# A change to a kernel

A Trainium2 kernel in raw Bass. Each change is traced through the code before it is run; then its result is given, and at the end why.

## The inputs

From the reference program:

~~~python
D_MODEL = 1024
BATCH = 1
SEQ = 256
DEPTH = 2
HEAD_DIM = 64
QBLOCK = 128
ROPE_THETA = 10000.0
PLE_DIM = 256
LN_EPS = 1e-5
RMS_EPS = 1e-6
NEG = -1e30
BIG = 1e30
A_HEADS = 8
IDX_HEADS = 8
IDX_DIM = 64
DSA_TOPK_MAX = 256
B_HEADS = 8
CMP_LEN = 32
CMP_STRIDE = 16
SEL_LEN = 32
SEL_BLOCKS_MAX = 8
WINDOW = 512
C_HEADS = 16
FORGET_BIAS_INIT = 3.0
N_EXPERTS = 64
TOP_K = 8
N_GROUPS = 8
TOPK_GROUPS = 4
D_EXPERT = 256
ROUTED_SCALE = 2.5
EXPERT_BLOCK = 256
N_EVEN = (DEPTH + 1) // 2
N_ODD = DEPTH // 2
ALPHA = (2.0 * DEPTH) ** 0.25
BETA = (8.0 * DEPTH) ** -0.25
MIX_A = A_HEADS * HEAD_DIM
MIX_B = B_HEADS * HEAD_DIM
MIX_EVEN = MIX_A + MIX_B
MIX_ODD = C_HEADS * HEAD_DIM
EVEN_SPLITS = (MIX_A, HEAD_DIM, HEAD_DIM, IDX_HEADS * IDX_DIM, IDX_DIM, IDX_HEADS, MIX_B, 6 * HEAD_DIM, 3 * B_HEADS)
EVEN_COLS = sum(EVEN_SPLITS)
ODD_SPLITS = (MIX_ODD, MIX_ODD, MIX_ODD, C_HEADS)
ODD_COLS = sum(ODD_SPLITS)
kernel_name = 'hybrid_dsa_nsa_fox_moe_trunk'
~~~

The reference program's inputs, by name, type and shape:

~~~text
x: float32 [1, 256, 1024]
p: float32 [2, 1, 256, 256]
ev_w_in: float32 [1, 1024, 2144]
ev_b_gate: float32 [1, 24]
ev_cmp_pos_k: float32 [1, 32, 64]
ev_cmp_w1_k: float32 [1, 2048, 64]
ev_cmp_w2_k: float32 [1, 64, 64]
ev_cmp_pos_v: float32 [1, 32, 64]
ev_cmp_w1_v: float32 [1, 2048, 64]
ev_cmp_w2_v: float32 [1, 64, 64]
ev_w_o: float32 [1, 1024, 1024]
od_w_in: float32 [1, 1024, 3088]
od_b_f: float32 [1, 16]
od_w_o: float32 [1, 1024, 1024]
ln1_g: float32 [2, 1024]
ln1_b: float32 [2, 1024]
ln2_g: float32 [2, 1024]
ln2_b: float32 [2, 1024]
router_w: float32 [2, 1024, 64]
router_bias: float32 [2, 64]
exp_w1: float32 [2, 64, 1024, 256]
exp_w3: float32 [2, 64, 1024, 256]
exp_w2: float32 [2, 64, 256, 1024]
sh_w1: float32 [2, 1024, 256]
sh_w3: float32 [2, 1024, 256]
sh_w2: float32 [2, 256, 1024]
ple_w_gate: float32 [2, 1024, 1024]
ple_w_proj: float32 [2, 256, 1024]
ple_norm_g: float32 [2, 1024]
~~~

## The kernel

This version passes the check below. Parts that the changes do not touch are left out, as marked.

~~~python
from contextlib import ExitStack
import numpy as np
import concourse.bass as bass
from concourse import mybir
ALU = mybir.AluOpType
ACT = mybir.ActivationFunctionType
F32 = mybir.dt.float32
F32R = mybir.dt.float32r
BF16 = mybir.dt.bfloat16
AX_X = mybir.AxisListType.X
P = 128
D = 1024
DC = D // P
SEQ = 256
NT = SEQ // P
DEPTH = 2
# ... lines 17 to 22 left out
ALPHA = (2.0 * DEPTH) ** 0.25
# ... lines 24 to 32 left out
NE = 64
# ... lines 34 to 38 left out
QA, KA, VA, QI, KI, WI, QB, KC, VC, KS, VS, KW, VW, GB = (
    0, 512, 576, 640, 1152, 1216, 1224, 1736, 1800, 1864, 1928, 1992, 2056, 2120)
EVEN_COLS = 2144
ODD_COLS = 3 * D + FOX_HEADS
SLOTS = 64
PAIRS = NE // 2
OCTETS = NE // 8
OSLOT = 8 * SLOTS
TILE_SLOTS = SLOTS // NT
RING = 4
SLOT = 6144
# ... lines 50 to 55 stand in the diff
IN_ORDER_FROM = 8
SHARED_AT = (EMBED_AT + 1, EMBED_AT + 2, EMBED_AT + 4, EMBED_AT + 5)
def home(e):
    return EARLY_HOMES[e] if e < len(EARLY_HOMES) else CYCLE[e % len(CYCLE)]
# ... lines 60 to 66 stand in the diff
C_COS = C_TRI + 2 * SEQ
C_SIN = C_COS + NT * 32
C_CCOS = C_SIN + NT * 32
# ... lines 70 to 76 left out
C_PART = C_IOTA + TILE_SLOTS + 1
# ... lines 78 to 80 left out
def constant_table():
# ... lines 82 to 112 left out
    t[:, C_IOTA:C_IOTA + TILE_SLOTS + 1] = np.arange(TILE_SLOTS + 1)
    return t
def build_trunk(nc, a, out):
    with ExitStack() as ctx:
# ... lines 117 to 119 left out
        def sem(name):
            if name not in sems:
                sems[name] = ctx.enter_context(nc.semaphore(name))
            return sems[name]
        ps = ctx.enter_context(nc.psum_tensor("ps", [P, 8, 512], F32))
        ring = sb("ring", RING, SLOT)
        const = sb("const", C_END)
        x_tok = sb("x_tok", NT, D)
        xT = sb("xT", DC, SEQ)
        proj = sb("proj", NT, EVEN_COLS)
        proj_at = nc.sbuf_base - NT * EVEN_COLS * 4
        qkT = sb("qkT", 17, SEQ)
# ... lines 132 to 146 stand in the diff
        o_tok = sb("o_tok", NT, D)
        gb_row = sb("gb_row", 2, D)
        router_w = sb("router_w", DC, NE)
        router_b = sb("router_b", NE)
# ... lines 151 to 156 left out
        gates = sb("gates", NT, NE)
# ... lines 158 to 163 left out
        y_acc = o_tok
# ... lines 165 to 167 left out
        selected_bf = (qkT[:, 16, P:P + P // 2].bitcast(BF16), selbias[:, 0, P:SEQ].bitcast(BF16))
# ... lines 169 to 172 left out
        v_fox = proj[:, :, :].rearrange("p t n -> p (t n)")[:, 0:NT * D].rearrange("p (t n) -> p t n", t=NT)
# ... lines 174 to 177 left out
        aug_q = proj_flat[:, NT * D:NT * D + 4 * SEQ].bitcast(BF16).rearrange("p (h n) -> p h n", h=8)
# ... lines 179 to 185 left out
        shared_w1 = qkT[:, 0:DC, :]
        shared_w3 = pT[:, :, :].rearrange("p a n -> p (a n)").rearrange("p (c f) -> p c f", c=DC)
        selbias_flat = selbias[:, :, :].rearrange("p t n -> p (t n)")
        shared_w2 = ((small[:, 0:PIECE], small[:, PIECE:D]), (selbias_flat, tmp_o))
        extra_w3 = proj_flat[:, NT * D:2 * NT * D].rearrange("p (c f) -> p c f", c=DC)
        extra_w1 = x_tok[:, :, :].rearrange("p t n -> p (t n)").rearrange("p (c f) -> p c f", c=DC)
        roped_flat = roped[:, :, :].rearrange("p t n -> p (t n)")
        extra_w2 = ((roped_flat[:, 2944:2944 + PIECE], roped_flat[:, 2944 + PIECE:2944 + D]),
                    (h_silu_all, router_w[:, :, :].rearrange("p c n -> p (c n)")))
# ... lines 195 to 200 stand in the diff
        gate_parts = rows[:, 494:497]
        gate_rest = rows[:, 136:136 + NT * NE].rearrange("p (t e) -> p t e", t=NT)
        chosen = roped[:, 1, 0:128].rearrange("p (t n) -> p t n", t=NT)
# ... lines 204 to 240 left out
        proj_pieces = {
            0: [(512, 1024), (1024, 1536), (1536, 2048), (2048, EVEN_COLS), (0, 512)],
            1: [(3 * D, ODD_COLS)] + [(c, c + PIECE) for c in range(0, 3 * D, PIECE)],
# ... lines 244 to 246 left out
        for L in range(DEPTH):
# ... lines 248 to 255 left out
            for e in range(NE):
                items.append(("expert", ("exp_down", L, e)))
            static_item([((0, 2 * D), (2, D), a["ple_w_proj"][L].rearrange("(p c) n -> p c n", c=2))], ("ple_mm", L, 0))
            for n in range(2):
                static_item([piece_by_head(a["ple_w_gate"][L], n * PIECE, (n + 1) * PIECE)], ("ple_mm", L, 1 + n))
        def release_value(rel):
# ... lines 262 to 265 left out
                return sem(f"wo_mm{L}"), 2 * (NT - 1) + n + 1
            if what == "exp_down":
                return sem("exp_down"), L * PAIRS + n // 2 + 1
# ... lines 269 to 275 stand in the diff
                loaded[k] = lin_total[k % RING]
                continue
            gate_place, at, down_place = home(e), home(e), down_home(e)
            gate_total[gate_place] += 16
            lin_total[at] += 16
# ... lines 281 to 287 stand in the diff
        def wait_item(eng, k):
            eng.wait_ge(w_loaded[k % RING], loaded[k])
        UP_N = DC * FE
        DOWN0 = 2 * UP_N
        def ffn_views(slot):
            w1 = ring[:, slot, 0:UP_N].rearrange("p (c f) -> p c f", c=DC)
            w3 = ring[:, slot, UP_N:2 * UP_N].rearrange("p (c f) -> p c f", c=DC)
            w2 = ring[:, slot, DOWN0:DOWN0 + 2 * D].rearrange("p (c n) -> p c n", c=2)
            return w1, w3, w2
        def by_f(h, t):
            return h.rearrange("p (f n) -> p f n", f=2)[:, :, t * P:(t + 1) * P]
        y_last = qkT[:, 2:4, :].rearrange("p a n -> p (a n)")
# ... lines 300 to 304 left out
        def rope_views(t, src, n, dst):
            to = o_tok if src == QA else roped
# ... lines 307 to 310 left out
            return (proj[:, t, src:src + n * HD].rearrange("p (n h k) -> p n h k", n=n, h=2),
                    to[:, t, dst * HD:(dst + n) * HD].rearrange("p (n h k) -> p n h k", n=n, h=2),
                    const[:, C_COS + 32 * t:C_COS + 32 * t + 32], const[:, C_SIN + 32 * t:C_SIN + 32 * t + 32])
        def rope(eng, step, src, dst, cs, sn, tmp, rows_=P):
# ... lines 315 to 343 left out
        def part_bank(t, half, part):
            return LAST_BANK[t] + half if part == 0 else LAST_BANK[0] + 1
        @block.sync
        def _(sp):
            rows_of = "(p c) f -> p (c f)"
            def gate_load(L, e):
                w1, to = a["exp_w1"][L, e], home(e)
                if to < RING:
                    sp.dma_start(ring[:, to, 0:UP_N], w1.rearrange(rows_of, c=DC)).then_inc(w1_loaded[to], 16)
                else:
                    sp.dma_start(first_w1 if to == APART else extra_w1, w1.rearrange("(p c) f -> p c f", c=DC))\
                      .then_inc(w1_loaded[to], 16)
            def lin_load(L, e):
                w3, to = a["exp_w3"][L, e], home(e)
                if to < RING:
                    sp.dma_start(ring[:, to, UP_N:2 * UP_N], w3.rearrange(rows_of, c=DC)).then_inc(w_loaded[to], 16)
                else:
                    sp.dma_start(first_w3 if to == APART else extra_w3, w3.rearrange("(p c) f -> p c f", c=DC))\
                      .then_inc(w_loaded[to], 16)
            def down_load(L, e, rows=(0, 1)):
                w2, to = a["exp_w2"][L, e], down_home(e)
# ... lines 365 to 372 stand in the diff
                    if 1 in rows:
                        for half in range(2):
                            sp.dma_start(extra_w2[1][half], rows_f[:, 1, half * PIECE:(half + 1) * PIECE]).then_inc(down_loaded[to], 16)
            def ffn_load(L, e):
                gate_load(L, e)
                lin_load(L, e)
                down_load(L, e)
            def last_lin_load(L):
                s, e = home(NE - 2), NE - 2
                for half in range(2):
                    cols = slice(half * UP_N // 2, (half + 1) * UP_N // 2)
                    sp.dma_start(ring[:, s:s + 2, UP_N + cols.start:UP_N + cols.stop],
# ... lines 385 to 397 stand in the diff
                sp.wait_ge(sem("exp_gate"), L * PAIRS + m + 1)
                for e in after:
                    gate_load(L, e)
                sp.wait_ge(sem("exp_up"), L * PAIRS + m + 1)
# ... lines 402 to 408 stand in the diff
                    eager_pair_load(L, m)
                    return
                first, second, following = 2 * m + 4, 2 * m + 5, 2 * m + 6
                behind = m > IN_ORDER_FROM
                sp.wait_ge(sem("exp_gate"), L * PAIRS + m + 1)
                gate_load(L, second)
                if second < NE - 1:
# ... lines 416 to 419 left out
                    if behind:
                        sp.wait_ge(sem("exp_down"), L * PAIRS + m)
                        down_load(L, first)
                        down_load(L, second)
# ... lines 424 to 429 left out
            def shared_load(L):
# ... lines 431 to 435 left out
                rows_f = a["sh_w2"][L].rearrange("(p f) n -> p f n", f=2)
                sp.dma_start(small[:, 0:D], rows_f[:, 0, :]).then_inc(sem("shared_w2_loaded"), 16)
                for half in range(2):
                    sp.dma_start(shared_w2[1][half], rows_f[:, 1, half * PIECE:(half + 1) * PIECE]).then_inc(sem("shared_w2_loaded"), 16)
            def apart_gate_load(L):
                if L == 0:
                    sp.wait_ge(sem("qkT_tp"), len(QKT_BATCHES) + NT)
                else:
                    sp.wait_ge(sem(f"ple_out{L - 1}"), 2 * NT)
# ... lines 445 to 451 stand in the diff
                sp.wait_ge(sem("gb_used"), NT * (3 * L + 1))
                down_load(L, 1)
                sp.wait_ge(sem("shared_h"), NT * (L + 1))
                down_load(L, 4, (1,))
            def over_load(L, e):
                up = rows_of
                done = sem(f"over_loaded{L}")
                sp.dma_start(ring[:, 0, 0:UP_N], a["exp_w1"][L, e].rearrange(up, c=DC)).then_inc(done, 16)
                sp.dma_start(ring[:, 0, UP_N:2 * UP_N], a["exp_w3"][L, e].rearrange(up, c=DC)).then_inc(done, 16)
                sp.dma_start(ring[:, 0, DOWN0:DOWN0 + 2 * D], a["exp_w2"][L, e].rearrange(up, c=2)).then_inc(done, 16)
            sp.dma_start(x_tok[:, 0, :], a["x"][0, 0:P, :]).then_inc(sem("x_loaded0"), 16)
            sp.dma_start(ident, a["const"][:, C_ID:C_ID + P]).then_inc(sem("ident_loaded"), 16)
            for L in range(DEPTH):
                k = first_item[L]
                e0 = expert_item[L]
                end = e0 + NE + 3
                while k < end:
                    if k == e0 + RING:
# ... lines 470 to 472 left out
                        k = e0 + NE
                        sp.wait_ge(sem("over_flag"), L + 1)
                        flag = sp.value_load(over_int[0:1, 0:1], min_val=0, max_val=1)
                        with sp.If(flag > 0):
                            sp.wait_ge(sem("exp_down"), (L + 1) * PAIRS)
                            over_load(L, 0)
                            with sp.Fori(1, NE) as e:
                                sp.wait_ge(sem(f"over_added{L}"), e)
                                over_load(L, e)
                            sp.wait_ge(sem(f"over_added{L}"), NE)
                        continue
                    if k == e0 + 2:
                        apart_gate_load(L)
# ... lines 486 to 491 stand in the diff
                        for n, row in enumerate(("ln2_g", "ln2_b")):
                            sp.dma_start(gb_row[:, n, :], a[row][L].partition_broadcast(P)).then_inc(sem("ln2_loaded"), 16)
                    if k >= RING:
                        sp.wait_ge(*release_value(items[k - RING][1]))
                    parts = items[k][0]
                    if parts == "expert":
                        ffn_load(L, {3: 0, 0: 5, 1: 2, 2: 3}[k % RING])
                    elif k == 0:
# ... lines 500 to 502 left out
                        sp.dma_start(x_tok[:, 1, :], a["x"][0, P:SEQ, :]).then_inc(sem("x_loaded1"), 16)
                        sp.dma_start(slot_view(k, n, c)[:, DC // 2:DC, :], src[:, DC // 2:DC, :]).then_inc(w_loaded[0], 16)
                    else:
                        for (lo, hi), (c, n), src in parts:
                            sp.dma_start(slot_view(k, n, c), src).then_inc(w_loaded[k % RING], 16)
# ... lines 508 to 510 left out
            for t in range(NT):
                for half in range(2):
                    for n, cols in enumerate(out_parts(DEPTH - 1, t, half)):
                        sp.wait_ge(sem(f"ple_out{DEPTH - 1}"), 2 * t + half + n + 1)
                        sp.dma_start(out[0, t * P:(t + 1) * P, cols], x_tok[:, t, cols]).then_inc(sem("out_stored"), 16)
            sp.wait_ge(sem("out_stored"), 32 * NT + 16)
        @block.gpsimd
        def _(pool):
# ... lines 519 to 549 left out
            def step(ins):
                steps[0] += 1
                ins.then_inc(sem("pool_step"), 1)
                pool.wait_ge(sem("pool_step"), steps[0])
            pool.wait_ge(sem("const_loaded"), 16)
            for n, (src, heads, dst) in enumerate(((KA, 1, 8), (QB, 8, 20), (KS, 2, 28), (QA, 8, 0))):
                if src == QA:
                    pool.wait_ge(sem("cmp_pe"), 2)
                for t in range(1 if src == QA else NT):
                    pool.wait_ge(sem(f"proj_t{t}_0"), (1, 3, 4, 5)[n])
                    ins = rope(pool, step, *rope_views(t, src, heads, dst), rope_tmp[:, :])
                    if t < NT - 1 and src != QA:
                        step(ins)
                ins.then_inc(sem("roped"), 1)
                pool.wait_ge(sem("roped"), n + 1)
            def rope_late_queries(part):
# ... lines 566 to 569 left out
                if part == 0:
                    pool.wait_ge(sem("proj_t1_0"), 5)
                    step(pool.tensor_tensor(tmp, q[:, :, 1, :], sn8, ALU.mult))
                elif part == 1:
                    step(pool.tensor_tensor(d, q, c.to_broadcast([P, 8, 2, 32]), ALU.mult))
                elif part == 2:
                    step(pool.tensor_tensor(d[:, :, 0, :], d[:, :, 0, :], tmp, ALU.subtract))
                else:
                    step(pool.tensor_tensor(tmp, q[:, :, 0, :], sn8, ALU.mult))
                    pool.tensor_tensor(d[:, :, 1, :], d[:, :, 1, :], tmp, ALU.add).then_inc(sem("roped"), 1)
                    pool.wait_ge(sem("roped"), 5)
            for L in range(DEPTH):
                if L:
                    load_layer(L)
                for v, (what, t, g) in enumerate(UNITS[L % 2]):
                    K = n_keys(t)
                    pool.wait_ge(sem("sc_coef"), FIRST_UNIT[L] + v + 1)
                    part = scores[:, v % 4, 0:4 * K].rearrange("p (s k) -> p s k", s=4)
                    pool.tensor_tensor(part, part, coef[:, v % 4, :].unsqueeze(2).to_broadcast([P, 4, K]), ALU.mult)\
# ... lines 589 to 607 stand in the diff
        def _(pe):
            def transpose_tile(src, t):
                for c in range(DC):
# ... lines 611 to 615 left out
            def transpose_normed(L, t, halves=(0, 1)):
                for half in halves:
                    pe.wait_ge(sem("ln2_out"), 2 * NT * L + 2 * t + half + 1)
                    for c in range(4 * half, 4 * half + 4):
                        ins = pe.transpose(ps[:, LAST_BANK[t] + half, (c % 4) * P:(c % 4 + 1) * P],
                                           x_tok[:, t, c * P:(c + 1) * P], ident)
# ... lines 622 to 624 left out
            def wait_chunk(j, t, c):
                if c == 0 and t == 0:
                    pe.wait_ge(sem("xT_half"), j + 1)
                elif c == (DC // 2 if t == 0 else 0):
# ... lines 629 to 633 left out
            def unit_scores(L, u):
                what, t, g = UNITS[L % 2][u]
                K = n_keys(t)
# ... lines 637 to 785 left out
            for L in range(DEPTH):
                if L % 2 == 0:
# ... lines 788 to 817 left out
                    def index_scores(batch):
                        if batch == 0:
                            pe.wait_ge(sem("qkT_copied"), 2)
                        for n in range(4 * batch, 4 * batch + 4):
# ... lines 822 to 825 left out
                            pe.matmul(ps[:, n % 4, 0:n_keys(t)], qkT[r, (10 + h) // 2, t * P:(t + 1) * P],
                                      qkT[r, 9, 0:n_keys(t)], start=True, stop=True).then_inc(sem("idx_mm"), 1)
# ... lines 828 to 973 left out
                def down_all(slot):
                    _, _, w2 = ffn_views(slot)
# ... lines 976 to 1006 left out
                transpose_tile(x_tok, 1)
# ... lines 1008 to 1012 left out
                for t in range(NT):
                    ins = pe.matmul(ps[:, 6 + t, 0:NE], const[:, C_TRI:C_TRI + P], chosen[:, t, :], start=True, stop=True)
# ... lines 1015 to 1018 left out
                def gather(o, j, bank=0, halves=(0, 1)):
                    if j == 0:
                        pe.wait_ge(sem("sel_built"), o + (O0 + 1))
# ... lines 1022 to 1031 stand in the diff
                    if u == 0:
                        pe.wait_ge(sem("sel_bf_built"), o + (O0 + 1))
                    bank = 6 if first else 2
                    pe.transpose(ps[:, bank, 0:HD].bitcast(BF16), sel_bf[:, u, :, :], ident_bf)
                    for b in range(2):
                        for t in range(NT):
                            q = (b * NT + t) * TILE_SLOTS
                            ins = pe.matmul(ps[q:q + TILE_SLOTS, bank, SEQ:SEQ + 3], sel_bf[:, u, t, b * TILE_SLOTS:(b + 1) * TILE_SLOTS],
                                            gates_bf[:, t, :, 2 * m + b], start=True, stop=True)
                    ins.then_inc(sem("selT_tp"), 1)
                def expert_views(e):
                    at = home(e)
                    w1, w3 = ffn_views(at)[0:2] if at < RING else (first_w1, first_w3) if at == APART else (extra_w1, extra_w3)
# ... lines 1045 to 1051 stand in the diff
                    for b in range(1 if w == 1 and m == PAIRS - 1 else 2):
                        e = 2 * m + b
                        if w == 0:
                            pe.wait_ge(w1_loaded[home(e)], gate_at[L, e])
                        else:
                            pe.wait_ge(w_loaded[home(e)], lin_at[L, e])
                    for c in range(DC):
                        if m == PAIRS - 1 and w == 1 and c == DC // 2:
                            pe.wait_ge(w_loaded[home(NE - 1)], lin_at[L, NE - 1])
# ... lines 1061 to 1074 left out
                def exp_down(m, half, by_half=False):
                    if half == 0:
                        for b in range(1 if by_half else 2):
                            e = 2 * m + b
                            pe.wait_ge(down_loaded[down_home(e)], down_at[L, e])
                        pe.wait_ge(sem("hT_copied"), m + (M0 + 1))
                        if m + M0 > 0:
                            pe.wait_ge(sem("y_split"), m + M0)
                    elif by_half:
                        pe.wait_ge(down_loaded[home(NE - 1)], down_at[L, NE - 1])
                    down_rows = [expert_views(2 * m + b)[2] for b in range(2)]
                    for f in range(2):
                        for b in range(2):
                            for t in range(NT):
                                q = (t * 2 + b) * TILE_SLOTS
                                h0 = (b * NT + t) * TILE_SLOTS
                                ins = pe.matmul(ps[q:q + TILE_SLOTS, 4 + half, :], hT[:, f, h0:h0 + TILE_SLOTS],
# ... lines 1092 to 1094 left out
                    elif by_half:
# ... lines 1096 to 1098 left out
                def scatter(m, half, par, bank=6):
# ... lines 1100 to 1105 left out
                    elif m + M0 > 0 or half:
                        pe.wait_ge(sem("y_added"), 2 * m + (2 * M0 + half))
                    for part in (y_hi, y_lo):
                        for t in range(NT):
                            ins = pe.matmul(ps[:, bank + t, :], selT[tile_rows(t), par, :],
                                            part[tile_rows(t), half * PIECE:(half + 1) * PIECE],
                                            start=(part is y_hi), stop=(part is y_lo))
                    ins.then_inc(sem("scattered"), 1)
                def pe_step(m, o, u, gather_next=True, selT_next=True, scatter_last=True):
# ... lines 1115 to 1137 left out
                    elif scatter_last:
# ... lines 1139 to 1151 left out
                        pe.wait_ge(sem("xe_copied"), 4 * o + (4 * O0 + 6))
                        gather(o + 1, 2)
                    exp_down(m, 1, by_half=not selT_next)
# ... lines 1155 to 1161 stand in the diff
                gather(0, 2, bank=4)
                pe.wait_ge(sem("xe_copied"), 4 * O0 + 1)
                gather(0, 3, bank=0)
# ... lines 1165 to 1179 left out
                for half in range(2):
                    cols = slice(half * PIECE, (half + 1) * PIECE)
# ... lines 1182 to 1195 left out
                with pe.If(flag > 0):
                    pe.wait_ge(sem("y_added"), 2 * (M0 + PAIRS) - 1)
                    pe.wait_ge(sem("pT_done"), L + 1)
                    pe.wait_ge(sem(f"over_h{L}"), NT)
# ... lines 1200 to 1204 left out
                    with pe.Fori(0, NE) as e:
                        pe.wait_ge(sem(f"over_loaded{L}"), 48 * e + 48)
                        up_all(0).then_inc(sem(f"over_up{L}"), 1)
                        pe.wait_ge(sem(f"over_h{L}"), e + (NT + 1))
                        down_all(0).then_inc(sem(f"over_down{L}"), 1)
                    pe.wait_ge(sem(f"over_added{L}"), NE)
# ... lines 1211 to 1221 left out
                for t in range(NT):
                    for n in range(2):
# ... lines 1224 to 1229 left out
                        for i, part in enumerate(out_parts(L, t, n)):
                            cols = slice(part.start - n * PIECE, part.stop - n * PIECE)
# ... lines 1232 to 1242 left out
        def _(act):
            def copy_T(name, count, t, banks=(0, 2)):
                if t == 0:
                    act.wait_ge(sem("xT_tp_half"), count // NT + 1)
                    act.activation(xT[:, 0:4, 0:P], ps[:, banks[0], :].rearrange("p (c n) -> p c n", c=4),
                                   ACT.Copy).then_inc(sem("xT_half"), 1)
                act.wait_ge(sem("xT_tp"), count + t + 1)
                c0 = 4 if t == 0 else 0
                act.activation(xT[:, c0:c0 + 4, t * P:(t + 1) * P],
                               ps[:, banks[t] + c0 // 4, :].rearrange("p (c n) -> p c n", c=4),
                               ACT.Copy).then_inc(sem(name), 1)
            def attention(L):
                units = UNITS[L % 2]
                U, B = len(units), FIRST_UNIT[L]
                for u in range(U + 4):
# ... lines 1258 to 1260 left out
                    if u < U:
                        what, t, g = units[u]
                        K = n_keys(t)
# ... lines 1264 to 1279 left out
                    if L == 0 and u == 4:
                        act.wait_ge(sem("cmp_pe"), 6)
                        act.activation(small_pT, ps[:, 6, 0:SEQ], ACT.Copy).then_inc(sem("cmp_pT_copied"), 1)
                    for n, (bank, t, last, c0) in enumerate(OUTS[L]):
                        if n % 2 == 0 and u == last + 4:
                            act.wait_ge(sem("pv_mm"), B + last + 1)
                            act.activation(xT[:, c0:c0 + 4, t * P:(t + 1) * P],
                                           ps[:, bank, :].rearrange("p (c n) -> p c n", c=4), ACT.Copy).then_inc(sem("oT_act"), 1)
            def copy_queries(t):
                act.wait_ge(sem("qkT_tp"), len(QKT_BATCHES) + t + 1)
                act.activation(qkT[:, 0:4, t * P:(t + 1) * P], ps[:, 5, :].rearrange("p (c n) -> p c n", c=4),
                               ACT.Copy, scale=SCALE).then_inc(sem("qkT_copied"), 1)
            def copy_pairs(m, scale=1.0):
# ... lines 1293 to 1295 left out
                act.activation(qkT[:, blocks[0]:blocks[0] + n, :],
                               ps[:, bank:bank + 2, :].rearrange("p b (c n) -> p (b c) n", c=2)[:, 0:n, :],
                               ACT.Copy, scale=scale).then_inc(sem("qkT_copied"), 1)
# ... lines 1299 to 1304 left out
            for L in range(DEPTH):
# ... lines 1306 to 1308 left out
                if L % 2 == 0:
# ... lines 1310 to 1325 left out
                    def duplicate(name, need, src):
                        act.wait_ge(sem(name), need)
                        if src == 28:
                            two = roped[:, :, src * HD:(src + 4) * HD].rearrange("p t (n q d) -> p t n q d", n=2, q=2)
                            act.activation(two[:, :, :, 1], two[:, :, :, 0], ACT.Copy).then_inc(sem("dup"), 1)
                            return
                        act.activation(roped[:, :, (src + 1) * HD:(src + 2) * HD], roped[:, :, src * HD:(src + 1) * HD],
                                       ACT.Copy).then_inc(sem("dup"), 1)
# ... lines 1334 to 1355 left out
                else:
# ... lines 1357 to 1362 left out
                    for j in range(4):
                        act.wait_ge(sem(f"proj_mm{L}"), NT + 2 * j + 1)
                        act.activation(qkT[:, 4 * j:4 * j + 2, :], ps[:, 2 * j % 4, :], ACT.Copy, scale=SCALE if j < 2 else 1.0)\
                           .then_inc(sem(f"proj_t0_{L}"), 1)
                    for j in range(2):
                        act.wait_ge(sem(f"proj_mm{L}"), NT + 8 + 2 * j + 1)
                        act.activation(v_fox[:, 0, j * PIECE:(j + 1) * PIECE], ps[:, 4 + 2 * j, :], ACT.Copy)\
                           .then_inc(sem(f"proj_t0_{L}"), 1)
                attention(L)
                def shared_silu(t):
# ... lines 1373 to 1391 stand in the diff
                shared_silu(1)
                tp += NT
                M0 = L * PAIRS
# ... lines 1395 to 1397 left out
                def xe_copy(o, j, bank=0):
# ... lines 1399 to 1401 left out
                    act.activation(xe_two(2 * j), ps[:, bank:bank + 2, :], ACT.Copy).then_inc(sem("xe_copied"), 1)
# ... lines 1403 to 1407 left out
                def hT_copy(m):
# ... lines 1409 to 1411 left out
                    act.activation(hT, ps[:, 3, 0:2 * P].rearrange("p (f n) -> p f n", f=2), ACT.Copy).then_inc(sem("hT_copied"), 1)
# ... lines 1413 to 1422 left out
                def y_high(m):
# ... lines 1424 to 1426 left out
                    act.activation(y_hi[:, :], ps[:, 4:6, :], ACT.Copy).then_inc(sem("y_high"), 1)
                def y_high_by_half(m):
                    act.wait_ge(sem("scattered"), 2 * m + 2 * M0)
                    act.wait_ge(sem("down_half"), L + 1)
                    act.activation(y_hi[:, 0:PIECE], ps[:, 4, :], ACT.Copy).then_inc(sem("y_high_half"), 1)
                    act.wait_ge(sem("exp_down"), m + (M0 + 1))
                    act.activation(y_last, ps[:, 5, :], ACT.Copy).then_inc(sem("y_high"), 1)
# ... lines 1434 to 1460 left out
                act.activation(ple_pT, ps[:, 0, :], ACT.Copy).then_inc(sem("pT_done"), 1)
# ... lines 1462 to 1499 left out
        def _(dve):
            step = [0]
            rs_count = [0]
            chain = sem("dve_step")
            def seq(ins):
                step[0] += 1
                ins.then_inc(chain, 1)
                dve.wait_ge(chain, step[0])
# ... lines 1508 to 1513 left out
            def topk_round(n):
                t = n // 8
                K = n_keys(t)
# ... lines 1517 to 1522 left out
                if n % 8 == 7:
                    seq(dve.tensor_scalar(s, s, TAKEN, 1.0, ALU.is_equal, ALU.subtract))
                    dve.scalar_tensor_tensor(selected_bf[t], s, -NEG, causal, ALU.mult, ALU.add).then_inc(sem("selected"), 1)
# ... lines 1526 to 1551 left out
            def unit_max(L, u):
                K = n_keys(UNITS[L % 2][u][1])
# ... lines 1554 to 1601 left out
            def variance(v, scale, eps):
                rs_count[0] += 1
                dve.tensor_scalar(var_eps, v, -0.5 * scale, -0.5 * eps, ALU.mult, ALU.add).then_inc(sem("var_ready"), 1)
# ... lines 1605 to 1641 left out
            def normed(L, which, t, src, loaded_rows, need):
# ... lines 1643 to 1647 left out
                for half in range(1 if which == 1 else 2):
                    cols = slice(0, D) if which == 1 else slice(half * PIECE, (half + 1) * PIECE)
# ... lines 1650 to 1652 left out
            def first_norm(L):
                for t in range(NT):
# ... lines 1655 to 1661 left out
                    normed(L, 1, t, x_tok, sem("gb_loaded"), 32 * (2 * L + 1))
            def second_norm(L, t):
                normed(L, 2, t, y_acc, sem("ln2_loaded"), 32 * (L + 1))
# ... lines 1665 to 1667 left out
            for L in range(DEPTH):
# ... lines 1669 to 1673 left out
                if L % 2 == 0:
# ... lines 1675 to 1698 left out
                    for n in range(NT * HEADS):
                        t, h = n // HEADS, n % HEADS
                        K = n_keys(t)
# ... lines 1702 to 1735 left out
                    dve.tensor_tensor(gate_sig.rearrange("p (t n) -> p t n", t=NT), proj[:, :, GB:GB + 24],
                                      bgate[:, :].unsqueeze(1).to_broadcast([P, NT, 24]), ALU.add).then_inc(sem("gate_z"), 1)
# ... lines 1738 to 1801 left out
                def one_hot(dst, o):
                    cols = slice(8 * o, 8 * o + 8) if isinstance(o, int) else bass.ds(8 * o, 8)
# ... lines 1804 to 1816 left out
                def sel_build(o):
                    if later(o, 1):
                        dve.wait_ge(sem("gathered"), 4 * o + 4 * O0)
                    one_hot(sel, o).then_inc(sem("sel_built"), 1)
# ... lines 1821 to 1839 left out
                def add_y(m, half, bank=6):
                    ys = y_acc[:, :, half * PIECE:(half + 1) * PIECE]
                    dve.wait_ge(sem("scattered"), 2 * m + (2 * M0 + half + 1))
                    if isinstance(m, int) and m == 0 and half == 0:
                        dve.wait_ge(sem("y_begun"), NT * (L + 1))
                    if later(m, 1):
                        dve.wait_ge(sem("y_added"), 2 * m + (2 * M0 + half - 1))
                    dve.tensor_tensor(ys, ps[:, bank:bank + 2, :], ys, ALU.add).then_inc(sem("y_added"), 1)
# ... lines 1848 to 1851 left out
                def add_shared(q):
                    cols = slice(q % 2 * PIECE, (q % 2 + 1) * PIECE)
                    ys = y_acc[:, q // 2, cols]
                    dve.wait_ge(sem("shared_down"), 4 * L + q + 1)
                    dve.tensor_tensor(ys, ps[:, 1, :], ys, ALU.add).then_inc(sem("shared_added"), 1)
                    dve.wait_ge(sem("shared_added"), 4 * L + q + 1)
                def y_low_by_half(m):
                    dve.wait_ge(sem("y_high_half"), L + 1)
                    dve.tensor_tensor(y_lo[:, 0:PIECE], ps[:, 4, :], y_hi[:, 0:PIECE], ALU.subtract).then_inc(sem("y_split"), 1)
                def add_last(t, half):
# ... lines 1862 to 1866 left out
                    else:
                        dve.wait_ge(sem("scattered"), 2 * (M0 + PAIRS - 1) + t + 1)
                        dve.tensor_tensor(ys, ps[:, bank + half, :], ys, ALU.add).then_inc(sem("y_added"), 1)
# ... lines 1870 to 1898 left out
                dve.tensor_scalar(over_int, over_all, float(TILE_SLOTS + 1), None, ALU.is_ge).then_inc(sem("over_flag"), 1)
                seq(dve.scalar_tensor_tensor(gates_over, place, float(TILE_SLOTS + 1), gates[:, :, :], ALU.is_ge, ALU.mult))
                dve_step(0, 0, 0, add=False)
# ... lines 1902 to 1916 left out
                dve_step(PAIRS - 1, OCTETS - 1, 3, gather_next=False)
                for half in range(2):
                    add_last(0, half)
# ... lines 1920 to 1928 stand in the diff
                        dve.wait_ge(sem(f"over_down{L}"), e + 1)
                        for t in range(NT):
                            ins = dve.scalar_tensor_tensor(y_acc[:, t, :], ps[:, 2 * t:2 * t + 2, :].rearrange("p b n -> p (b n)"),
                                                           gates_over[:, t, bass.ds(e, 1)], y_acc[:, t, :], ALU.mult, ALU.add)
                        ins.then_inc(sem(f"over_added{L}"), 1)
                    dve.wait_ge(sem(f"over_added{L}"), NE)
                    for half in range(2):
                        dve.bn_stats(stats[:, 0, half, :], y_acc[:, 0, half * PIECE:(half + 1) * PIECE])                           .then_inc(sem(f"over_added{L}"), 1)
                    dve.wait_ge(sem(f"over_added{L}"), NE + 2)
# ... lines 1938 to 1944 left out
                for t in range(NT):
                    dve.wait_ge(sem("ple_sq"), NT * L + t + 1)
                    rsqrt(ple_ss[:, t:t + 1], 1.0 / D, RMS_EPS)
                    dve.wait_ge(sem("gb_loaded"), 32 * (2 * L + 2))
                    seq(dve.scalar_tensor_tensor(y_acc[:, t, :], ps[:, PLE_BANK[t]:PLE_BANK[t] + 2, :].rearrange("p b n -> p (b n)"),
                                                 rstd, gb_row[:, 0, :], ALU.mult, ALU.mult))
                    dve.engine_nop().then_inc(sem("gb_used"), 1)
                for t in range(NT):
                    for half in range(2):
                        for n, cols in enumerate(out_parts(L, t, half)):
# ... lines 1955 to 1977 left out
~~~

## The check

Each version is built for the chip and then run in the instruction-level simulator with its race detector on. The run must end, and the outputs must be finite and agree with the reference within bounds. A version can fail by a data race, a semaphore race, a deadlock, NaN or inf, wrong values, a read of memory that it has not written, or a refusal by the build. The simulator fills memory that was never written with NaN and refuses most reads of bytes that still belong to an earlier tile. The race detector takes semaphore waits and drains, with what follows from them, as order. Queue order serves between TensorE's matmuls and transposes, except in the row-tile case below; on another engine it does not order a compute instruction's write after an earlier compute instruction's read, whatever the distance. It also counts as data races, when nothing orders them, two engines on one PSUM bank and 32-partition quadrant, reads included; two matmuls from different row tiles of one tiling mode into one bank and quadrant; and two Pool instructions in which different Q7 cores both read or both write the same 16 partitions, the cores being counted from each operand's start partition. A wait on an engine's compute instruction covers its earlier compute instructions. Most reads of SBUF or PSUM bytes last written under another tensor's name are refused, padding included.

## Change 1, to the kernel above

~~~diff
--- before.py
+++ after.py
@@ -50,6 +50,7 @@
 PIECE = 512
 FIFTH = RING
 APART = RING + 1
+LATE = RING + 2
 EARLY_HOMES = (3, APART, 1, 2, FIFTH)
 CYCLE = (0, 3, 1, 2, FIFTH)
 EMBED_AT = PAIRS // 2
@@ -60,7 +61,7 @@
 def room_of(e):
     return {6: 0, 7: 2, 8: 3}.get(e, e - len(CYCLE))
 def down_home(e):
-    return (3, APART, 1, 2, FIFTH, 0)[e % 6]
+    return (3, APART, 1, 2, FIFTH, 0, LATE)[e % 7]
 C_ID = 0
 C_CAUSAL = C_ID + P
 C_TRI = C_CAUSAL + SEQ
@@ -132,15 +133,14 @@
         qkT_at = nc.sbuf_base - 17 * SEQ * 4
         y_hi = nc.alloc_sbuf_tensor_at("y_hi", [P, D], F32R, offset=qkT_at)
         y_lo = nc.alloc_sbuf_tensor_at("y_lo", [P, D], F32R, offset=qkT_at + 4 * D)
-        x_lo = nc.alloc_sbuf_tensor_at("x_lo", [P, NT, D], F32R, offset=qkT_at + 8 * D)
         hT = qkT[:, 16, :].rearrange("p (f n) -> p f n", f=2)
         roped = sb("roped", NT, 2048)
         roped_at = nc.sbuf_base - NT * 2048 * 4
         selT = nc.alloc_sbuf_tensor_at("selT", [P, 2, P], F32R, offset=roped_at + 4 * 1024)
-        sel = nc.alloc_sbuf_tensor_at("sel", [P, NT, 8 * TILE_SLOTS], F32R, offset=roped_at + 4 * (2048 + 384))
+        sel = nc.alloc_sbuf_tensor_at("sel", [P, NT, 8 * TILE_SLOTS], F32, offset=roped_at + 4 * (2048 + 384))
         sel_bf = nc.alloc_sbuf_tensor_at("sel_bf", [P, 4, NT, SLOTS], BF16, offset=roped_at + 4 * (1024 + 2 * P))
         pT = sb("pT", 2, 1024)
-        x_hi = nc.alloc_sbuf_tensor_at("x_hi", [P, NT, D], F32R, offset=proj_at)
+        x_rows = nc.alloc_sbuf_tensor_at("x_rows", [P, NT, D], F32, offset=proj_at)
         gates_bf = nc.alloc_sbuf_tensor_at("gates_bf", [P, NT, 3, NE], BF16, offset=proj_at + 4 * DC * OSLOT)
         ident_bf = ctx.enter_context(nc.sbuf_tensor("ident_bf", [P, P], BF16))[:, :]
         causal_bf = ctx.enter_context(nc.sbuf_tensor("causal_bf", [P, P], BF16))[:, :]
@@ -195,6 +195,7 @@
         first_w1 = o_tok[:, :, :].rearrange("p t n -> p (t n)").rearrange("p (c f) -> p c f", c=DC)
         first_w3 = qkT[:, 0:DC, :]
         first_w2 = gb_row
+        late_w2 = qkT[:, DC:2 * DC, :].rearrange("p a n -> p (a n)").rearrange("p (f n) -> p f n", f=2)
         h_silu = roped[:, 0, 1536:1792]
         h_exp = roped[:, 0, 1792:2048]
         slot_gate = rows[:, 492:494]
@@ -269,7 +270,7 @@
             return sem(f"ple_mm{L}"), NT * 2 + n if n else NT
         assert all(expert_item[L] % RING == EARLY_HOMES[0] for L in range(DEPTH))
         loaded, gate_at, lin_at, down_at = {}, {}, {}, {}
-        gate_total, lin_total, down_total = [0] * (APART + 1), [0] * (APART + 1), [0] * (APART + 1)
+        gate_total, lin_total, down_total = [0] * (APART + 1), [0] * (APART + 1), [0] * (LATE + 1)
         for k, (parts, (_, L, e)) in enumerate(items):
             if parts != "expert":
                 lin_total[k % RING] += 16 * len(parts)
@@ -281,7 +282,7 @@
             down_total[down_place] += 48 if down_place == FIFTH else 32 if e >= NE - 2 else 16
             gate_at[L, e], lin_at[L, e], down_at[L, e] = gate_total[gate_place], lin_total[at], down_total[down_place]
         w_loaded = [sem(f"w_loaded{s}") for s in range(APART + 1)]
-        down_loaded = [sem(f"down_loaded{s}") for s in range(APART + 1)]
+        down_loaded = [sem(f"down_loaded{s}") for s in range(LATE + 1)]
         w1_loaded = [sem(f"w1_loaded{s}") for s in range(APART + 1)]
         def slot_view(k, n, c):
             return ring[:, k % RING, 0:c * n].rearrange("p (c n) -> p c n", c=c)
@@ -365,8 +366,8 @@
                 rows_f = w2.rearrange("(p f) n -> p f n", f=2)
                 if to < RING:
                     sp.dma_start(ring[:, to, DOWN0:DOWN0 + 2 * D], w2.rearrange(rows_of, c=2)).then_inc(down_loaded[to], 16)
-                elif to == APART:
-                    sp.dma_start(first_w2[:, :, :], rows_f).then_inc(down_loaded[to], 16)
+                elif to in (APART, LATE):
+                    sp.dma_start((first_w2 if to == APART else late_w2)[:, :, :], rows_f).then_inc(down_loaded[to], 16)
                 else:
                     if 0 in rows:
                         sp.dma_start(roped_flat[:, 2944:2944 + D], rows_f[:, 0, :]).then_inc(down_loaded[to], 16)
@@ -385,13 +386,13 @@
                                  a["exp_w3"][L, e:e + 2].rearrange("e (p c) f -> p e (c f)", c=DC)[:, :, cols])\
                       .then_inc(w_loaded[s + half], 16)
             def last_down_load(L):
-                s, e = home(NE - 2), NE - 2
                 for half in range(2):
                     cols = slice(half * PIECE, (half + 1) * PIECE)
-                    for b in range(2):
-                        w2 = ring[:, s + b, DOWN0:DOWN0 + 2 * D].rearrange("p (c f) -> p c f", c=2)
-                        sp.dma_start(w2[:, :, cols], a["exp_w2"][L, e + b].rearrange("(p c) f -> p c f", c=2)[:, :, cols])\
-                          .then_inc(down_loaded[s + half], 16)
+                    for e in (NE - 2, NE - 1):
+                        at = down_home(e)
+                        w2 = late_w2 if at == LATE else ffn_views(at)[2]
+                        sp.dma_start(w2[:, :, cols], a["exp_w2"][L, e].rearrange("(p c) f -> p c f", c=2)[:, :, cols])\
+                          .then_inc(down_loaded[down_home(NE - 2 + half)], 16)
             def eager_pair_load(L, m):
                 after = [e for e in range(6, NE) if room_of(e) // 2 == m]
                 whole = [e for e in after if e < NE - 2]
@@ -402,7 +403,7 @@
                 for e in whole:
                     lin_load(L, e)
                 sp.wait_ge(sem("exp_down"), L * PAIRS + m + 1)
-                for e in range(2 * m + 6, min(2 * m + 8, NE - 2)):
+                for e in range(2 * m + 7, min(2 * m + 9, 2 * IN_ORDER_FROM + 6)):
                     down_load(L, e)
             def pair_load(L, m):
                 if m < IN_ORDER_FROM:
@@ -445,7 +446,7 @@
                 gate_load(L, 1)
             def fifth_load(L):
                 sp.wait_ge(sem("router_mm"), NT * (L + 1))
-                sp.wait_ge(sem("x_split"), NT * (L + 1))
+                sp.wait_ge(sem("x_rows"), NT * (L + 1))
                 gate_load(L, 4)
                 sp.wait_ge(sem("shared_w1_used"), L + 1)
                 lin_load(L, 1)
@@ -486,6 +487,7 @@
                         shared_load(L)
                         lin_load(L, 4)
                         down_load(L, 4, (0,))
+                        down_load(L, 6)
                     if k == e0 + NE + 1:
                         sp.wait_ge(sem("exp_down"), L * PAIRS + PAIRS - 1)
                         sp.wait_ge(sem("gb_used"), NT * (3 * L + 1))
@@ -589,19 +591,13 @@
                         .then_inc(sem("sc_scaled"), 1)
                     if L == 0 and v < 4:
                         rope_late_queries(v)
-                for t in range(NT):
-                    pool.wait_ge(sem("x_high"), NT * L + t + 1)
-                    pool.tensor_tensor(x_lo[:, t, :].rearrange("p (c n) -> p n c", c=DC),
-                                       x_tok[:, t, :].rearrange("p (n c) -> p n c", c=DC),
-                                       x_hi[:, t, :].rearrange("p (c n) -> p n c", c=DC), ALU.subtract).then_inc(sem("x_split"), 1)
                 pool.wait_ge(sem("place_max"), L + 1)
                 pool.partition_all_reduce(over_all, over_row, P, bass.bass_isa.ReduceOp.max).then_inc(sem("place_all"), 1)
                 pool.wait_ge(sem("exp_gate"), L * PAIRS + 1)
+                pool.wait_ge(sem("x_rows"), NT * (L + 1))
                 for t in range(NT):
-                    step(pool.tensor_tensor(y_acc[:, t, :].rearrange("p (n c) -> p n c", c=DC),
-                                            x_hi[:, t, :].rearrange("p (c n) -> p n c", c=DC),
-                                            x_lo[:, t, :].rearrange("p (c n) -> p n c", c=DC), ALU.add))
-                    pool.tensor_scalar(y_acc[:, t, :], y_acc[:, t, :], ALPHA, None, ALU.mult).then_inc(sem("y_begun"), 1)
+                    pool.tensor_scalar(y_acc[:, t, :].rearrange("p (n c) -> p n c", c=DC),
+                                       x_rows[:, t, :].rearrange("p (c n) -> p n c", c=DC), ALPHA, None, ALU.mult).then_inc(sem("y_begun"), 1)
                 pool.wait_ge(sem("exp_up"), L * PAIRS + PAIRS - 4)
                 load_rows(L, 2)
         @block.tensor
@@ -1022,10 +1018,9 @@
                     for c in halves:
                         by_tile = ps[:, bank + c, :].rearrange("p (e t s) -> p e t s", e=8, t=NT)
                         for t in range(NT):
-                            for part in (x_hi, x_lo):
-                                ins = pe.matmul(by_tile[:, :, t, :], part[:, t, (2 * j + c) * P:(2 * j + c + 1) * P],
-                                                sel[:, t, :].rearrange("p (e s) -> p e s", e=8),
-                                                start=(part is x_hi), stop=(part is x_lo), skip_group_check=True)
+                            ins = pe.matmul(by_tile[:, :, t, :], x_rows[:, t, (2 * j + c) * P:(2 * j + c + 1) * P],
+                                            sel[:, t, :].rearrange("p (e s) -> p e s", e=8),
+                                            start=True, stop=True, skip_group_check=True)
                     if 1 in halves:
                         ins.then_inc(sem("gathered"), 1)
                 def sel_transpose(m, o, u, first=False):
@@ -1045,7 +1040,7 @@
                     at = down_home(e)
                     if at == FIFTH:
                         return w1, w3, lambda f, half: extra_w2[f][half]
-                    w2 = ffn_views(at)[2] if at < RING else first_w2
+                    w2 = ffn_views(at)[2] if at < RING else first_w2 if at == APART else late_w2
                     return w1, w3, lambda f, half: w2[:, f, half * PIECE:(half + 1) * PIECE]
                 def exp_up(m, o, u, w):
                     views = [expert_views(2 * m + b)[w] for b in range(2)]
@@ -1155,7 +1150,7 @@
                     if gathers:
                         pe.wait_ge(sem("xe_copied"), 4 * o + (4 * O0 + 7))
                         gather(o + 1, 3)
-                pe.wait_ge(sem("x_split"), NT * (L + 1))
+                pe.wait_ge(sem("x_rows"), NT * (L + 1))
                 gather(0, 0, bank=0)
                 gather(0, 1, bank=6)
                 pe.wait_ge(sem("shared_h"), NT * (L + 1))
@@ -1373,19 +1368,19 @@
                     act.wait_ge(sem("shared_up"), NT * L + t + 1)
                     act.activation(by_f(h_silu_all, t), ps[:, 4 + t, 0:SEQ].rearrange("p (f n) -> p f n", f=2), ACT.Silu)\
                        .then_inc(sem("shared_silu"), 1)
-                def x_high(t):
+                def x_copy(t):
                     act.wait_ge(sem("ln1_out"), NT * L + t + 1)
-                    act.activation(x_hi[:, t, :].rearrange("p (c n) -> p c n", c=DC),
-                                   x_tok[:, t, :].rearrange("p (n c) -> p c n", c=DC), ACT.Copy).then_inc(sem("x_high"), 1)
+                    act.activation(x_rows[:, t, :].rearrange("p (c n) -> p c n", c=DC),
+                                   x_tok[:, t, :].rearrange("p (n c) -> p c n", c=DC), ACT.Copy).then_inc(sem("x_rows"), 1)
                 def router_exp(t):
                     act.wait_ge(sem("router_mm"), NT * L + t + 1)
                     act.activation(sig[:, t, :], ps[:, 6 + t, 0:NE], ACT.Exp, scale=-1.0).then_inc(sem("router_e"), 1)
                 rsqrt_guess()
-                x_high(0)
+                x_copy(0)
                 copy_T("xT_act", tp, 0)
                 router_exp(0)
                 rsqrt_guess()
-                x_high(1)
+                x_copy(1)
                 copy_T("xT_act", tp, 1)
                 router_exp(1)
                 shared_silu(0)
@@ -1920,9 +1915,8 @@
                     stats_of(0, half)
                 with dve.If(flag > 0):
                     for t in range(NT):
-                        dve.tensor_tensor(x_tok[:, t, :].rearrange("p (n c) -> p n c", c=DC),
-                                          x_hi[:, t, :].rearrange("p (c n) -> p n c", c=DC).bitcast(F32),
-                                          x_lo[:, t, :].rearrange("p (c n) -> p n c", c=DC).bitcast(F32), ALU.add).then_inc(sem(f"over_h{L}"), 1)
+                        dve.tensor_copy(x_tok[:, t, :].rearrange("p (n c) -> p n c", c=DC),
+                                        x_rows[:, t, :].rearrange("p (c n) -> p n c", c=DC)).then_inc(sem(f"over_h{L}"), 1)
                     with dve.Fori(0, NE) as e:
                         dve.wait_ge(sem(f"over_silu{L}"), e + 1)
                         dve.tensor_tensor(h_all, h_silu_all, ps[:, 5, :], ALU.mult).then_inc(sem(f"over_h{L}"), 1)
~~~

### Trace

1. The diff, in order.
 - Constants: adds `LATE = 6`; `down_home` goes from period 6 to period 7, `(3, APART, 1, 2, FIFTH, 0, LATE)[e % 7]`.
 - Tensors: `x_lo` removed; `sel` becomes F32; `x_hi` becomes F32 `x_rows` at `proj_at`.
 - `late_w2`: a view of qkT blocks 8 to 15.
 - `down_total` and `down_loaded` grow to 7 entries.
 - `down_load`: a branch for LATE.
 - `last_down_load`: places through `down_home`, increments `down_loaded[down_home(NE - 2 + half)]`.
 - `eager_pair_load`: range 2m+7 to min(2m+9, 22).
 - `fifth_load`, first gather: wait on `x_rows` in place of `x_split`.
 - New `down_load(L, 6)` beside `shared_load(L)`.
 - Pool: the x_lo subtraction goes; y_begun becomes one `tensor_scalar` from `x_rows`.
 - PE gather: one matmul per tile, start and stop both True.
 - `expert_views`: LATE gives `late_w2`.
 - ACT: `x_high` becomes `x_copy`, semaphore `x_rows`.
 - DVE overflow path: a copy in place of an add.

2. Geometry of `late_w2`. qkT has 17 blocks of 256 floats. Blocks 8 to 15 are bytes 8192 to 16383 past `qkT_at`, exactly where `x_lo` stood. `y_hi` and `y_lo` hold bytes 0 to 8191 and `hT` is block 16. 2048 floats split as (f=2, n=1024), matching `rows_f`. The bytes are written and read under qkT's name, so no other tensor's write stands between. No overlap.

3. Is `x_rows` written before its reads? `x_copy(t)` writes all 1024 columns of tile t and increments `x_rows` by 1, twice a layer. The gather waits for NT*(L+1), that is 2 and then 4; so do Pool and `fifth_load`. ACT is the only incrementer. A semaphore sharing a tensor's name already occurs with `roped`. The rearranged views agree: written as "(c n)" from x_tok "(n c)", and read by Pool back into that order. That closes it.

4. Does `fifth_load` still protect x_tok, which `extra_w1` aliases? Pool used to read x_tok and no longer does. The remaining printed readers are ACT's `x_copy`, covered by `x_rows`, and the transposes, which are upstream of `router_mm`. Covered.

5. Pool's neighbours. The two `tensor_scalar` calls write different tiles of `y_acc` and read different tiles of `x_rows`, all starting at partition 0, so each core keeps its own partitions. The removed `step` served a read-after-write that no longer exists. The `exp_gate` wait, which guards `first_w1` in o_tok, stays. DVE waits `y_begun` >= NT*(L+1), still two increments. Pool touches no PSUM.

6. Gather operands. `x_rows` and `sel` are both F32, K = 128 and M = 128, and each tile writes its own columns of the bank. Does a second `first_mm` in the bank harm the first tile? The Trainium skill's PSUM page says `first_mm` clears bits and not data, and here nothing accumulates afterwards, since each is a complete product. Correct.

7. Homes of the down weights by hand. e = 0..6 go to 3, APART, 1, 2, FIFTH, 0, LATE; e = 7 to 3; e = 13 to LATE; e = 21 to 3; e = 62 (62 % 7 = 6) to LATE; e = 63 (63 % 7 = 0) to slot 3. Under the old period 6, 62 went to slot 1 and 63 to slot 2. `home` is unchanged: CYCLE[62 % 5 = 2] = 1 and CYCLE[63 % 5 = 3] = 2. So for the last two experts `home` and `down_home` used to agree and now differ.

8. Load order. `eager_pair_load` at m = 0 loads 7 and 8 after `exp_down` >= 1; their places were held by experts 0 and 1, pair 0. At m = 7 the range is 21 to 21; its place was held by 14, pair 7, done. The in-order path at m = 9 waits for pair 8 and loads 22 and 23, whose places were held by 15 and 16, pairs 7 and 8. Expert 6 comes from the new line. So 0 to 61 are each loaded once, and 62 and 63 by `last_down_load`. No place is overwritten early. Whether `shared_load` waits for every read of qkT blocks 8 to 15 stands in left-out lines.

9. `last_down_load` increments. For half 0, two DMAs bring column half 0 of both experts and add 32 to `down_loaded[LATE]`. For half 1, two add 32 to `down_loaded[3]`. This agrees with `32 if e >= NE - 2`. Totals in layer 0: slot 3 serves 0, 7, ..., 63, ten experts, 9*16 + 32 = 176, so `down_at[0, 63] = 176`. LATE serves 6, 13, ..., 62, nine experts, 8*16 + 32 = 160.

10. Who waits for these? In `exp_down` with half == 0, the wait is `pe.wait_ge(down_loaded[down_home(e)], down_at[L, e])`; for e = 62 that is `down_loaded[6]` >= 160, met. With half == 1 the printed and unchanged lines are `elif by_half:` / `pe.wait_ge(down_loaded[home(NE - 1)], down_at[L, NE - 1])`. This indexes by `home(63)` = 2, while the value belongs to slot 3. PE therefore waits for `down_loaded[2]` >= 176.

11. Can `down_loaded[2]` reach 176 in layer 0? Slot 2 serves 3, 10, 17, ..., 59, which is nine experts at 16 each, 144. The last loads no longer add to it. The next increments belong to layer 1's expert 3, whose loading lies behind that layer's items; those come in SP's order behind layer 0's last items, whose release waits for the last `exp_down`, which needs this very PE matmul. Static items and the overflow loads use `w_loaded` and `over_loaded`. So 144 is final and 176 is never met.

12. Is the branch taken? `exp_down(m, 1, by_half=not selT_next)` takes it where no selT follows, the last pair. `y_high_by_half` waits on `down_half`, and `exp_up` splits m == PAIRS - 1 in the same way, so the halved form exists for pair 31. PE stops at the second half of pair 31 in layer 0; `exp_down` stays one short, and ACT's `y_high_by_half`, DVE and the stores wait behind it. This holds on every schedule.

13. Weighing. The name, alignment and ordering checks of the x_rows rewrite close. One possible risk remains, the unseen wait before `down_load(L, 6)`, but it is only possible. The mismatched semaphore index is certain: a wait for 176 on a count that ends at 144. The forecast is a hang in layer 0's last pair.

Verdict before the run: it deadlocks (chance of passing: 3 in 100).

### Result

The version deadlocked.

~~~text
DeadlockException: Deadlock detected!
simulate(): machine quiescent with 40 timeline(s) still parked — deadlock:
  core 0 I-10133: parked on SemWait { wait: SyncWait { sync_type: semaphore, id: 216, ant_name: Some("scattered_half"), wait_mode: sem_ge_imm, wait_value: Some(1), wait_reg: None }, receive_overhead_ns: 7 }
  core 0 I-436: parked on SemWait { wait: SyncWait { sync_type: semaphore, id: 140, ant_name: Some("exp_down"), wait_mode: sem_ge_imm, wait_value: Some(32), wait_reg: None }, receive_overhead_ns: 0 }
  core 0 I-4387: parked on SemWait { wait: SyncWait { sync_type: semaphore, id: 108, ant_name: Some("down_loaded2"), wait_mode: sem_ge_imm, wait_value: Some(176), wait_reg: None }, receive_overhead_ns: 29 }
[cut]
~~~

## Trying a fix

Steps 10 to 12 found this. The PE wait on `down_loaded2` for 176 pairs `home(NE - 1)` with a count kept under `down_home(NE - 1)`; `exp_down` 32 and `scattered_half` 1 likely park behind it. The message is cut. The index must be `down_home(NE - 1)`.

~~~diff
--- before.py
+++ after.py
@@ -1077,5 +1077,5 @@
                             pe.wait_ge(sem("y_split"), m + M0)
                     elif by_half:
-                        pe.wait_ge(down_loaded[home(NE - 1)], down_at[L, NE - 1])
+                        pe.wait_ge(down_loaded[down_home(NE - 1)], down_at[L, NE - 1])
                     down_rows = [expert_views(2 * m + b)[2] for b in range(2)]
                     for f in range(2):
~~~

Slot 3 receives nine loads of 16 and two of 32 in total, so `down_loaded[3]` reaches 176 in layer 0 and twice that in layer 1, covering column half 1 of experts 62 and 63. The `home` indices left for gate and linear weights match their loads. The remaining risk is a fault hidden in later code, or the unseen wait before `down_load(L, 6)`; the run reached pair 31, which makes both look small. Chance of passing: 87 in 100.

The patched version passed the check.

The pass confirms that the index was the fault and that nothing later in the run fails; the patched version was not run on a chip. The patch cures it, adds no order and gives up no part of the change. The forecast's view of the wait before `down_load(L, 6)` rests on left-out lines.

## Why change 1 failed

The rule comes from the code: a wait for a count needs increments of that same semaphore that reach it, so the index must name the place under which the awaited value was counted. Before the change `down_home(63)` and `home(63)` were both 2, which made the line correct. A chip would hang too; the Trainium skill's page on debugging hangs lists unsatisfiable semaphore waits as a cause. That is not run.

The trace in hindsight. The forecast was right, for the right cause. Steps 9 to 11 decided it, and they hold. Step 4's list of the printed readers of x_tok is incomplete: it leaves out DVE's `normed(L, 1, t, x_tok, ...)`, and the later `transpose_normed` and output stores are not upstream of `router_mm`. This does not bear on the hang. Step 12 rested partly on the left-out lines that call `pe_step` with `selT_next`; the parked wait confirms that the halved branch was reached. Step 8's count of one load each for experts up to 61 also leaned on left-out lines. The doubt it left open, the wait before `down_load(L, 6)`, stands in left-out lines; the patched version keeps that load and passes, so the simulator finds no fault there.

To carry over. When a change gives one of two placement functions a new period, check each wait that indexes a semaphore by the other function, above all where the two used to agree for the last elements, and compare the awaited count with that semaphore's own total.
